# A change to a kernel

A Trainium2 kernel in Tile. Each change is traced through the code before it is run; then its result is given, and at the end why.

## The inputs

From the reference program:

~~~python
D_MODEL = 1024
BATCH = 1
SEQ = 1024
DEPTH = 1
DEC_BATCH = 8
DEC_SEQ = 4
PAST_LEN = 4096
PAGE_SIZE = 128
N_HEADS_A = 8
N_KV_A = 2
HD_A = 64
GROUP_A = N_HEADS_A // N_KV_A
WINDOW = 128
BLOCK = WINDOW
ROPE_THETA = 500000.0
ROPE_DIM = HD_A // 4
N_HEADS_R = 4
DK_R = 128
DV_R = 256
RET_CHUNK = 128
RET_THETA = 10000.0
D_FF = 3 * D_MODEL
CONV_W = 3
EPS = 1e-6
NEG_INF = -1e30
Q_A = N_HEADS_A * HD_A
KV_A = N_KV_A * HD_A
QK_R = N_HEADS_R * DK_R
V_R = N_HEADS_R * DV_R
D_IN = Q_A + 2 * KV_A + 2 * QK_R + 2 * V_R + 2 * D_MODEL
kernel_name = 'hybrid_swa_sink_retention_convffn_step'
_drawn_inputs = setup_inputs
def setup_inputs(seed: int = 0) -> dict:
    key = jax.random.key(seed)
    ks = jax.random.split(key, 20)
    F2 = 2 * D_FF
    def nrm(k, shape, scale):
        return jax.random.normal(k, shape, jnp.float32) * scale
    return {
        'x_prompt': nrm(ks[0], (BATCH, SEQ, D_MODEL), 1.0),
        'x_sample': nrm(ks[1], (DEC_BATCH, DEC_SEQ, D_MODEL), 1.0),
        'cache_k': nrm(ks[2], (DEPTH, DEC_BATCH, WINDOW, N_KV_A, HD_A), 1.0),
        'cache_v': nrm(ks[3], (DEPTH, DEC_BATCH, WINDOW, N_KV_A, HD_A), 1.0),
        'state_ret': nrm(ks[4], (DEPTH, DEC_BATCH, N_HEADS_R, DK_R, DV_R), 0.3),
        'state_conv': nrm(ks[5], (DEPTH, DEC_BATCH, CONV_W - 1, F2), 1.0),
        'w_in': nrm(ks[6], (DEPTH, D_MODEL, D_IN), D_MODEL ** -0.5),
        'attn_sinks': nrm(ks[7], (DEPTH, N_HEADS_A), 0.5),
        'w_a_proj': nrm(ks[8], (DEPTH, Q_A, D_MODEL), Q_A ** -0.5),
        'w_r_proj': nrm(ks[9], (DEPTH, V_R, D_MODEL), V_R ** -0.5),
        'w_o': nrm(ks[10], (DEPTH, D_MODEL, D_MODEL), D_MODEL ** -0.5),
        'g_pre_mix': 1.0 + nrm(ks[11], (DEPTH, D_MODEL), 0.05),
        'g_post_mix': 1.0 + nrm(ks[12], (DEPTH, D_MODEL), 0.05),
        'g_pre_ffn': 1.0 + nrm(ks[13], (DEPTH, D_MODEL), 0.05),
        'g_post_ffn': 1.0 + nrm(ks[14], (DEPTH, D_MODEL), 0.05),
        'w_up': nrm(ks[15], (DEPTH, D_MODEL, F2), D_MODEL ** -0.5),
        'conv_w': nrm(ks[16], (DEPTH, CONV_W, F2), CONV_W ** -0.5),
        'conv_b': nrm(ks[17], (DEPTH, F2), 0.01),
        'w_down': nrm(ks[18], (DEPTH, D_FF, D_MODEL), D_FF ** -0.5),
    }
def setup_inputs(seed=0):
    import zlib
    import numpy as np
    out = dict(_drawn_inputs(seed))
    spreads = {}
    factors = {'attn_sinks': 22.64, 'conv_b': 6.899}
    for name, (base, spread) in spreads.items():
        noise = np.random.default_rng([zlib.crc32(name.encode()), seed]).standard_normal(out[name].shape)
        drawn = base * np.exp(spread * noise) if base else spread * noise
        out[name] = __import__('jax').numpy.asarray(drawn.astype(out[name].dtype))
    for name, factor in factors.items():
        out[name] = (out[name] * factor).astype(out[name].dtype)
    return out
~~~

## The kernel

This version passes the check below. Parts that the changes do not touch are left out, as marked.

~~~python
import itertools
import numpy as np
from contextlib import ExitStack
import concourse.bass as bass
import concourse.tile as tile
from concourse import mybir
from concourse.masks import make_identity
F32 = mybir.dt.float32
F32R = mybir.dt.float32r
U32 = mybir.dt.uint32
AF = mybir.ActivationFunctionType
ALU = mybir.AluOpType
AX = mybir.AxisListType
PSUM = bass.MemoryType.PSUM
DRAM = bass.MemoryType.DRAM
P = 128
D = 1024
KD = D // P
SEQ = 1024
NB = 8
DB, DS = 8, 4
NS = DB * DS
T = NS + SEQ
SMP = 8
CHUNKS = [(0, 288), (288, 384), (672, 384)]
CTILES = [(8, 0, 1), (2, 3, 4), (5, 6, 7)]
LCHUNKS = [(0, 416), (416, 384), (800, 256)]
LTILES = [(8, 0, 1, 2), (3, 4, 5), (6, 7)]
PAST = 4096
DFF = 3072
F2 = 2 * DFF
NPAIR = DFF // P
SLICE = 4
EPS = 1e-6
NEG = -1e30
Q0, K0, V0, QR0, KR0, VR0, GR0, GA0, GM0 = (
    0, 512, 640, 768, 1280, 1792, 2816, 3840, 4864)
GAMMA = [1.0 - 2.0 ** (-5 - h) for h in range(4)]
DK_SCALE = 128.0 ** -0.5
def rows(tt):
    return NS if tt == SMP else P
def cols(tt):
    return slice(0, NS) if tt == SMP else slice(NS + P * tt, NS + P * tt + P)
def constants():
    f = np.float32
    pos = np.concatenate([np.tile(PAST + np.arange(DS), DB), np.arange(SEQ)]).astype(f)
    half = 8
    inv = (f(1) / np.power(500000.0, np.arange(half) / half).astype(f)).astype(f)
    ang = (pos[None, :] * inv[:, None]).astype(f)
    ca, sa = np.cos(ang).astype(f), np.sin(ang).astype(f)
    acos, asin = np.concatenate([ca, ca]), np.concatenate([-sa, sa])
    lin = np.concatenate([np.arange(63, dtype=f) * f(1 / 63), np.ones(1, f)])
    ang = (f(1) / np.power(1e4, lin.astype(np.float64)).astype(f)).astype(f)
    ang = np.repeat(ang, 2)
    th = (pos[None, :] * ang[:, None]).astype(f)
    rcos, rsin = np.cos(th).astype(f), np.sin(th).astype(f)
    rsin[0::2] *= f(-1)
    i = np.arange(P)
    up = np.zeros((P, 2, P), np.uint32)
    up[:, :, :] = (i[None, None, :] > i[:, None, None])
    tri = np.zeros((P, 1, P), f)
    tri[:, 0, :] = i[:, None] <= i[None, :]
    smask = np.full((P, T), NEG, f)
    dmask = np.zeros((P, 4, 2, P), f)
    oeps = np.ones((P, 2, 4), f)
    kdec = np.zeros((P, 2, 4), f)
    bm = np.zeros((P, DB), f)
    for b in range(DB):
        for t in range(DS):
            for g in range(4):
                r = g * NS + b * DS + t
                smask[r, b * P + t + 1:(b + 1) * P] = 0
                smask[r, DB * P + DS * b:DB * P + DS * b + t + 1] = 0
                bm[r, b] = 1
    for h in range(4):
        g = np.float64(GAMMA[h])
        dmask[:, h, 0, :] = np.where(i[:, None] <= i[None, :],
                                     (g ** -(i + 1.0) * DK_SCALE)[:, None], 0)
        oeps[:, 0, h] = EPS * g ** (-2.0 * (i + 1.0))
        kdec[:, 0, h] = g ** (127.0 - i) * DK_SCALE
        t = i % DS
        oeps[:, 1, h] = EPS * g ** (-2.0 * (t + 1.0))
        kdec[:, 1, h] = g ** (3.0 - t) * DK_SCALE
        for r in range(P):
            j = r % NS
            dmask[r, h, 1, j:(j // DS + 1) * DS] = g ** -(j % DS + 1.0) * DK_SCALE
    return dict(acos=acos, asin=asin, rcos=rcos, rsin=rsin, up=up, tri=tri, smask=smask,
                dmask=dmask, oeps=oeps, kdec=kdec, bm=bm)
A_SHUF = [i + 8 if i < 8 else (i - 8 if i < 16 else i) for i in range(32)]
R_SHUF = [i ^ 1 for i in range(32)]
NPRE = 3
N_T = 16
NGA = 2
NGR = 4
NG1 = 1
NLAST = 2
A11, A12, A22, S1, S2, S3, S4 = range(7)
PORD = (A11, A12, S2, S3, A22, S1, S4)
HW = T // 4
ROWS_A22 = [(0, NS), (NS, P), (NS + P, HW - NS - P), (2 * HW + 8, P), (2 * HW + 8 + P, P)]
ROWS_S4 = [(HW, P), (HW + P, P), (2 * HW - 8, 16)]
LASTP = [(0, 136, [(3 * HW, 8), (3 * HW + 8, P)]), (136, 128, [(3 * HW + 136, P)])]
NU = 6 * DB
UW = NU + 2 + SEQ
def trunk(ctx, tc, I, O):
    nc = tc.nc
    mult, add, sub = ALU.mult, ALU.add, ALU.subtract
    V, S, G, TE = nc.vector, nc.scalar, nc.gpsimd, nc.tensor
    ld, st = nc.sync, nc.gpsimd
    def pool(name, bufs=1, stack=None, side="right", **kw):
        if stack is not None:
            kw.update(side=side, reuse_waits="tile")
        return (stack or ctx).enter_context(tc.tile_pool(name=name, bufs=bufs, **kw))
    w_in, w_up, w_down = I["w_in"][0], I["w_up"][0], I["w_down"][0]
    w_o, w_a, w_r = I["w_o"][0], I["w_a_proj"][0], I["w_r_proj"][0]
    xp, xs_in = I["x_prompt"][0], I["x_sample"].rearrange("b t d -> (b t) d")
    dram = pool("dram", space=DRAM)
    gm_d = dram.tile([2 * KD, P, T], F32, name="gm_d")
    a_d = dram.tile([KD, P, T], F32, name="a_d")
    z_d = dram.tile([4, P, 7, 2, HW], F32, name="z_d")
    r_d = dram.tile([4, 1, P, KD, 2 * P], F32, name="r_d")
    new_d = dram.tile([2, NS, P], F32, name="new_d")
    qk_d = dram.tile([4, 2, P, T], F32, name="qk_d")
    gr_d = dram.tile([4, 2, P, T], F32, name="gr_d")
    b12_d = dram.tile([2, P, 4, HW], F32, name="b12_d")
    v_d = dram.tile([4, NB + 1, P, 256], F32, name="v_d")
    x2_d = dram.tile([NB + 1, P, D], F32, name="x2_d")
    h_d = dram.tile([NPAIR, P, T], F32, name="h_d")
    t_d = dram.tile([NPAIR // 2, P, 4, 2, HW], F32, name="t_d")
    s_d = dram.tile([4, 3, P, KD, 2 * P], F32, name="s_d")
    cst = pool("cst")
    sml = pool("sml", 4)
    wraw = pool("wraw", 2)
    wsp = pool("wsp", 3)
    x_stack, t_stack, ps_stack, tr_stack, at_stack = (ExitStack() for _ in range(5))
    xpool = pool("xpool", stack=x_stack, side="left")
    tpool = pool("tpool", N_T, stack=t_stack, side="left")
    def ppool(name, bufs, stack):
        return pool(name, bufs, stack=stack, side="left", space=PSUM)
    def small_pools():
        return [ppool(n, b, ps_stack) for n, b in (("pmm", 2), ("pa", 3), ("pb", 2), ("pc1", 1))]
    pmm, pa, pb, pc1 = small_pools()
    def TT(name, shape=(P, T), dt=F32):
        return tpool.tile(list(shape), dt, name=name, tag="T")
    gt_stack, rt_stack, ph_stack = ExitStack(), ExitStack(), ExitStack()
    gpool = pool("gpool", 2, stack=gt_stack)
    rpool = pool("rpool", 3, stack=rt_stack)
    def RT(name):
        return rpool.tile([P, 384], F32, name=name, tag="rope")
    def GT(name):
        return gpool.tile([P, 384], F32, name=name, tag="stage")
    def pin(ins):
        tc.keep_in_program_order(ins)
    PIN = [False]
    def pinned(ins):
        if PIN[0]:
            pin(ins)
    def psum(pl, tag, dt=F32):
        return pl.tile([P, 512], dt, name="ps_" + tag, tag=tag)
    def ps_mm():
        return psum(pmm, "mm")
    def ps_a(dt=F32):
        return psum(pa, "a", dt)
    def ps_b(dt=F32):
        return psum(pb, "b", dt)
    def ps_c(dt=F32):
        return psum(pc1, "c", dt)
    def ps_8(j=0):
        return psum(p8, "mt"[j])
    def ps_t():
        return ps_8(1)
    ident = cst.tile([P, P], F32, name="ident")
    make_identity(nc, ident)
    mhalf = cst.tile([P, 16], F32, name="mhalf")
    G.memset(mhalf, -0.5)
    X = (xpool.tile([P, KD, T], F32R, name="xh"), xpool.tile([P, KD, T], F32R, name="xl"))
    def f32(ap):
        return ap.bitcast(F32)
    def ew(eng, out, in0, in1, op):
        if eng is V:
            pinned(V.scalar_tensor_tensor(out=out, in0=in0, scalar=1.0, in1=in1, op0=mult, op1=op))
        else:
            eng.tensor_tensor(out=out, in0=in0, in1=in1, op=op)
    def split(hi, lo, src, eng=None):
        pinned(S.copy(out=hi, in_=src))
        ew(eng or V, lo, src, f32(hi), sub)
    def weights(k, n, parts, where=None, eng=None, later=None):
        raw = wraw.tile([P, k, n], F32, name="w_raw", tag="raw")
        for dst, src in parts:
            ld.dma_start(out=dst(raw), in_=src)
        if where is not None:
            tag = {"tag": "T"} if where is tpool else {"bufs": 2}
            hi = where.tile([P, k, n], F32R, name="w_hiT", **tag)
            lo = where.tile([P, k, n], F32R, name="w_loT", **tag)
        else:
            hi = wsp.tile([P, k, n], F32R, name="w_hi", tag="hi")
            lo = wsp.tile([P, k, n], F32R, name="w_lo", tag="lo")
        if later is not None:
            later.append(lambda: pinned(S.copy(out=hi, in_=raw)))
            later.append(lambda: ew(eng or V, lo, raw, f32(hi), sub))
            return hi, lo
        S.copy(out=hi, in_=raw)
        ew(eng or V, lo, raw, f32(hi), sub)
        return hi, lo
    def wcols(w, c0, n, r0=0, k=KD, **kw):
        src = w[r0:r0 + k * P, c0:c0 + n].rearrange("(k p) n -> p k n", p=P)
        return weights(k, n, [(lambda r: r, src)], **kw)
    def mm3(ps, wh, wl, xh, xl, start, stop, **kw):
        TE.matmul(ps, wh, xh, start=start, stop=False, **kw)
        TE.matmul(ps, wh, xl, start=False, stop=False, **kw)
        TE.matmul(ps, wl, xh, start=False, stop=stop, **kw)
    def sample_cols(t):
        for i in range(2):
            G.tensor_copy(out=t[:, :, NS * i:NS * i + NS], in_=X[i][:, :, 0:NS])
    def actX(k, c0, n):
        return X[0][:, k, c0:c0 + n], X[1][:, k, c0:c0 + n]
    def gemm_chunk(w, act, c0, n, nk=KD, n0=0, ps=None):
        wh, wl = w
        ps = ps_mm() if ps is None else ps
        for k in range(nk):
            xh, xl = act(k, c0, n)
            mm3(ps[:, :n], wh[:, k, n0:n0 + P], wl[:, k, n0:n0 + P], xh, xl, k == 0, k == nk - 1)
        return ps[:, :n]
    def gemm(w, act, evac, nk=KD, n0=0):
        for ci, (c0, n) in enumerate(CHUNKS):
            evac(ci, c0, n, gemm_chunk(w, act, c0, n, nk, n0))
    def rsqrt_mean(ss, n, r, c, eps=EPS):
        ms = sml.tile([P, 16], F32, name="ms")
        pinned(V.tensor_scalar(out=ms[:r, :c], in0=ss, scalar1=1.0 / n, scalar2=eps, op0=mult, op1=add))
        rs = sml.tile([P, 16], F32, name="rs")
        G.tensor_tensor(out=rs[:r, :c], in0=ms[:r, :c], in1=mhalf[:r, :c], op=ALU.pow)
        return rs[:r, :c]
    def quad_sums(w, d, m, pt, kk, q):
        q = q[:, :, :2 * P]
        for u in range(2):
            r0, c0 = 1024 * pt + 512 * kk, (m + 4 * u) * P
            pin(ld.dma_start(out=q[:, :, u * P:u * P + P],
                             in_=w[r0:r0 + 512, c0:c0 + P].rearrange("(k p) n -> p k n", p=P)))
        a11, a12, a21, a22 = (q[:, r::2, u * P:u * P + P] for u in range(2) for r in range(2))
        ew(V, a22, a21, a22, add)
        ew(V, a21, a11, a21, sub)
        ew(V, a11, a22, a11, sub)
        ew(V, a12, a12, a11, sub)
        st.dma_start(out=d[m, pt, :, 4 * kk:4 * kk + 4], in_=q)
    def down_sums(n, q):
        quad_sums(w_down, s_d, n // 6, n // 2 % 3, n % 2, q)
    def quad_weights(raw, w, d, p, c, pt):
        for e in range(2):
            m = 2 * c + e
            if p in (A11, A12, A22):
                v = w[1024 * pt:1024 * pt + 1024].rearrange("(k r p) n -> r p k n", r=2, p=P)
                src = v[p != A11, :, :, (m + 4 * (p == A22)) * P:(m + 4 * (p == A22) + 1) * P]
            else:
                r, u = {S2: (0, 0), S4: (1, 0), S3: (0, 1), S1: (1, 1)}[p]
                src = d[m, pt, :, r::2, u * P:u * P + P]
            ld.dma_start(out=raw[:, 4 * e:4 * e + 4], in_=src)
        hi = wsp.tile([P, KD, P], F32R, name="w_hi", tag="hi")
        lo = wsp.tile([P, KD, P], F32R, name="w_lo", tag="lo")
        split(hi, lo, raw)
        return hi, lo
    NSPL = [0]
    wx = {}
    def w_split(src, eng):
        NSPL[0] += 1
        if NSPL[0] % 7 == 0:
            t = wx["sum"].tile([P, 8, P], F32R, name="w7x")
        else:
            t = wsp.tile([P, 8, P], F32R, name="w7", tag=("hi", "lo")[NSPL[0] % 7 % 2])
        S.copy(out=t[:, 0:4], in_=src)
        ew(eng, t[:, 4:8], src, f32(t)[:, 0:4], sub)
        return t
    NRAW = [0]
    def pair_weights(w, c0, c1):
        r = []
        for c in (c0, c1):
            NRAW[0] += 1
            raw = (wx["raw"] if NRAW[0] % 3 == 0 else wraw).tile([P, KD, P], F32, name="w_raw", tag="raw")
            ld.dma_start(out=raw, in_=w[:, c:c + P].rearrange("(k p) n -> p k n", p=P))
            r.append(raw)
        return r[0][:, 0:4], r[0][:, 4:8], r[1][:, 0:4], r[1][:, 4:8]
    def pair_split(ws):
        a11, a12, a21, a22 = ws
        s1, s2 = [wx["sum"].tile([P, 4, P], F32, name="s%d" % q) for q in range(2)]
# ... lines 284 to 294 left out
    def quad(j, r, half, a, b):
        c = (2 * j + half) * HW
        return [f32(x)[:, 4 * r:4 * r + 4, c + a:c + b] for x in X]
    def combos(j, a, b, tiles):
        b11, b12, b21, b22 = (quad(j, r, half, a, b) for r in range(2) for half in range(2))
        t2, t3, t = [x[:, :, a:b] for x in tiles]
        ew(V, t3, b22[0], b12[0], sub)
        ew(V, t, b22[1], b12[1], sub)
        ew(V, t3, t3, t, add)
        ew(V, t2, t3, b11[0], add)
        ew(V, t2, t2, b11[1], add)
        ew(V, t, b21[0], t2, sub)
        ew(V, t, t, b21[1], add)
    def t1(j, out, t2, eng):
        b22 = quad(j, 1, 1, 0, HW)
        ew(eng, out, b22[0], t2, sub)
        ew(eng, out, out, b22[1], add)
    def b12_X(j):
        c = (2 * j + 1) * HW
        return X[0][:, 0:4, c:c + HW], X[1][:, 0:4, c:c + HW]
    def xop(ex, p, j, k):
        if (p, j) in ex:
            return ex[p, j][0][:, k], ex[p, j][1][:, k]
        r, half = {A11: (0, 0), A12: (1, 0), S1: (0, 1), S4: (1, 1)}[p]
        c = (2 * j + half) * HW
        return X[0][:, 4 * r + k, c:c + HW], X[1][:, 4 * r + k, c:c + HW]
    def seven(ws, ex, bank, dst, evict, after=None, prime=False):
        banks = {}
        def product(p, j, t):
            b, first = {A11: (0, True), A12: (0, False), S2: (1, False), S3: (1, False),
                        A22: (1, False), S1: (2, True), S4: (2, False)}[p]
            if (j, b) not in banks:
                banks[j, b] = bank(j, b)[:, :HW]
                if b == 1:
                    if prime:
                        TE.matmul(banks[j, 1], t[:, 0], xop(ex, p, j, 0)[0], start=True, stop=True)
                    S.copy(out=banks[j, 1], in_=banks[j, 0])
            ps = banks[j, b]
            for k in range(4):
                xh, xl = xop(ex, p, j, k)
                mm3(ps, t[:, k], t[:, 4 + k], xh, xl, first and k == 0, k == 3,
                    skip_group_check=not first)
            c12, c22 = dst(0, j, 1), dst(1, j, 1)
            if p == S2:
                S.copy(out=c12, in_=ps)
            elif p == A12:
                evict(0, j, 0, ps)
            elif p == S3:
                S.copy(out=c22, in_=ps)
                V.tensor_tensor(out=c22, in0=banks[j, 2], in1=c22, op=add)
            elif p == A22:
                evict(1, j, 0, ps)
            elif p == S4:
                V.tensor_tensor(out=c12, in0=ps, in1=c12, op=add)
        for p, t in zip((A11, S1, S2, A12, S3, A22, S4), ws):
            for j in range(2):
                product(p, j, t)
            if after is not None:
                after(p)
    def project_v(h, xs8, eng):
        wv = [wcols(w_in, VR0 + 256 * h, 256, 512 * i, 4) for i in range(2)]
        for tt in list(range(NB)) + [SMP]:
            ps = ps_mm()[:, :256]
            c = cols(tt)
# ... lines 359 to 367 left out
            if tt == SMP:
                S.copy(out=t, in_=ps[32:64])
                V.tensor_tensor(out=t, in0=ps[0:32], in1=t, op=add)
            elif eng is V:
                V.tensor_copy(out=t, in_=ps)
            else:
                S.copy(out=t, in_=ps)
            st.dma_start(out=v_d[h, tt, :rows(tt)], in_=t)
    def load_x(dst, tt):
        return ld.dma_start(out=dst, in_=xs_in if tt == SMP else xp[tt * P:(tt + 1) * P, :])
    def to_X(src, tt, psf, qs=None):
        n, c = rows(tt), cols(tt)
        per = min(KD, 512 // n)
        for q in range(KD // per) if qs is None else qs:
            ps = psf()
            for k in range(per):
                TE.transpose(ps[:, k * n:(k + 1) * n],
                             src[:, (per * q + k) * P:(per * q + k + 1) * P], ident[:n, :n])
            v = ps[:, :per * n].rearrange("p (k t) -> p k t", k=per)
            split(X[0][:, per * q:per * q + per, c], X[1][:, per * q:per * q + per, c], v)
    def bcast(vec, name):
        t = TT(name, (P, D))
        ld.dma_start(out=t, in_=vec.partition_broadcast(P))
        return t
    def rope(ps, c0, n, mask, cosT, sinT, out):
        sh = RT("sh")
        V.stream_shuffle(sh[:, :n], ps, mask)
        t1 = RT("t1") if out is None else out
        V.tensor_tensor(out=t1[:, :n], in0=ps, in1=cosT[:, c0:c0 + n], op=mult)
        V.tensor_tensor(out=sh[:, :n], in0=sh[:, :n], in1=sinT[:, c0:c0 + n], op=mult)
        V.tensor_tensor(out=t1[:, :n], in0=t1[:, :n], in1=sh[:, :n], op=add)
        return t1[:, :n]
    def norm_load(tt):
        xt = (TT("xt", (P, D)) if tt in (SMP, 0, 1) else p0.tile([P, D], F32, name="xt", bufs=2))[:rows(tt)]
        pin(load_x(xt, tt))
        return xt
    def norm_square(xt):
        n = xt.shape[0]
        xn = p0.tile([P, D], F32, name="xn", bufs=3)[:n]
        ss = sml.tile([P, 1], F32, name="ss")[:n]
        pinned(S.activation(xn, xt, AF.Square, accum_out=ss))
        return xn, ss
    def norm_scale(xn, xt, r, g, n=slice(0, D)):
        pinned(V.scalar_tensor_tensor(out=xn[:, n], in0=xt[:, n], scalar=r, in1=g, op0=mult, op1=mult))
    def norm_in(tt, xt=None):
        n = rows(tt)
        xt = norm_load(tt) if xt is None else xt
        xn, ss = norm_square(xt)
        norm_scale(xn, xt, rsqrt_mean(ss, D, n, 1), g_pre[:n])
        PIN[0] = False
        to_X(xn, tt, ps_a)
    attp = pool("attp", 1, stack=at_stack)
    p0 = pool("p0", 1, stack=ph_stack)
    g_row = p0.tile([1, D], F32, name="g_row")
    one = p0.tile([1, P], F32, name="one")
# ... lines 423 to 426 left out
    g_pre = p0.tile([P, D], F32, name="g_pre")
# ... lines 428 to 431 left out
    kv8 = attp.tile([P, 2, 2, P], F32, name="kv8")
    kT8 = attp.tile([P, NS], F32, name="kT8")
    qs8 = attp.tile([P, 2, 4, NS], F32, name="qs8")
# ... lines 435 to 469 left out
    def q_weights(j, **kw):
        def src(c0):
            return w_in[:, c0:c0 + 64].rearrange("(k p) n -> p k n", p=P)
        return weights(KD, P, [(lambda r: r[:, :, 0:64], src(64 * j)),
                               (lambda r: r[:, :, 64:128], src(256 + 64 * j))], **kw)
    def ev_q(j):
        def ev(ci, c0, n, ps):
            t = rope(ps, c0, n, A_SHUF, acos, asin, None)
            for v in range(2):
                a, b = halves[v], halves[1 - v]
                q = qS[j][v]
                S.activation(q[a, c0:c0 + n], t[a], AF.Copy, scale=0.125)
                V.scalar_tensor_tensor(out=q[b, c0:c0 + n], in0=t[a], scalar=0.125,
                                       in1=f32(q[a, c0:c0 + n]), op0=mult, op1=sub)
                if ci == 0:
                    S.activation(qs8[a, v, j, :], t[a, 0:NS], AF.Copy, scale=0.125)
        return ev
    def ev_gm(m):
        def ev(ci, c0, n, ps):
            t = GT("gstage")[:, :n]
            S.copy(out=t, in_=ps)
            st.dma_start(out=gm_d[m, :, c0:c0 + n], in_=t)
        return ev
# ... lines 493 to 506 left out
    def gain(hf):
        pin(S.copy(out=g_pre[:, hs[hf]], in_=gps[hf]))
# ... lines 509 to 540 left out
    def AT(name, shape, dt=F32, **kw):
        return ap.tile(list(shape), dt, name=name, **kw)
# ... lines 543 to 565 left out
    def attn_pair(jp, blk):
# ... lines 567 to 581 left out
        negm = sml.tile([P, 4], F32, name="negm")
        V.tensor_reduce(out=negm, in_=comb, axis=AX.X, op=ALU.max, negate=True)
        den = sml.tile([P, 4], F32, name="den")
# ... lines 585 to 597 left out
            for s in range(2):
                V.tensor_tensor(out=pc[:, s], in0=f32(ph[:, s]), in1=tri.broadcast_to([P, 4, P]), op=mult)
        po = ps_c().rearrange("p (v g q) -> p v g q", v=2, g=2)
        tmp = AT("pvt", (P, 2, P))
        for v in range(2):
            ops = [(vS[v][:, blk - 1, :], ph), (dS[v][:, blk - 1, :], pc)] if blk else [(vS[v][:, 0, :], ph)]
            for i, (w, pr) in enumerate(ops):
                for s in range(2):
                    TE.matmul(po[:, v], w, pr[:, s, 2 * v:2 * v + 2, :],
                              start=i == 0 and s == 0, stop=i == len(ops) - 1 and s == 1)
            a, b = halves[v], halves[1 - v]
            S.copy(out=tmp[a], in_=po[b, v])
            V.tensor_tensor(out=tmp[a], in0=po[a, v], in1=tmp[a], op=add)
        for jj in range(2):
            split(qS[2 * jp + jj][0][:, c], qS[2 * jp + jj][1][:, c], tmp[:, jj])
    for j in range(2, 4):
        qS.append([TT("qS%d%d" % (j, v), dt=F32R) for v in range(2)])
    for blk in range(NB):
        attn_pair(0, blk)
    for m in range(NG1):
        gemm(wcols(w_in, GA0 + m * P, P), actX, ev_gm(m))
    for j in (2, 3):
        gemm(q_weights(j), actX, ev_q(j))
    for blk in range(NB):
        attn_pair(1, blk)
    for m in range(NG1, NGA):
        gemm(wcols(w_in, GA0 + m * P, P), actX, ev_gm(m))
    smask, cvt, ckT = TT("smask"), TT("cvt", (P, DB, P)), TT("ckT", (P, DB * P))
    ld.dma_start(out=smask, in_=I["smask"])
    ld.dma_start(out=cvt, in_=I["cache_v"][0].rearrange("b r k d -> r b (k d)"))
    ld.dma_start(out=ckT, in_=I["ckT"])
    o8 = AT("o8", (P, P), tag="o8")
    pT9 = AT("pT9", (P, P), tag="pvt")
    G.memset(pT9, 0.0)
    for v in range(2):
        sc = TT("sc", (P, T + 1))
        lq = qs8[:, v].rearrange("p g t -> p (g t)")
        for c0, n, rhs in ((0, 512, ckT[:, 0:512]), (512, 512, ckT[:, 512:]), (SEQ, NS, kT8)):
            ps = ps_a()
            TE.matmul(ps[:, :n], lq, rhs, start=True, stop=True)
            V.tensor_tensor(out=sc[:, c0:c0 + n], in0=ps[:, :n], in1=smask[:, c0:c0 + n], op=add)
        G.tensor_copy(out=sc[:, T:], in_=sinkc[:, v:v + 1])
        negm = sml.tile([P, 1], F32, name="negm8")
        V.tensor_reduce(out=negm, in_=sc, axis=AX.X, op=ALU.max, negate=True)
        den = sml.tile([P, 4], F32, name="den")[:, :1]
        S.activation(sc, sc, AF.Exp, bias=negm, accum_out=den)
        V.reciprocal(out=den, in_=den)
        V.tensor_scalar(out=sc, in0=sc, scalar1=den, scalar2=None, op0=mult)
        pT = AT("pT", (P, DB, P), tag="pc", bufs=2)
        for q in range(2):
            ps = ps_b()
            for i in range(4):
                TE.transpose(ps[:, i * P:(i + 1) * P], sc[:, (4 * q + i) * P:(4 * q + i + 1) * P], ident)
            S.copy(out=pT[:, 4 * q:4 * q + 4, :], in_=ps.rearrange("p (b q) -> p b q", q=P))
        ps = ps_b()
        TE.transpose(ps[:NS, :P], sc[:, SEQ:T], ident)
        S.copy(out=pT9[:NS, :], in_=ps[:NS, :P])
        a = halves[v]
        po = ps_c()
        for b in range(DB):
            TE.matmul(po[a, :P], cvt[:, b, a], pT[:, b, :], start=b == 0, stop=False)
        TE.matmul(po[a, :P], kv8[:, 1, 1, a], pT9, start=False, stop=True)
        S.copy(out=o8[a], in_=po[a, :P])
    for j in range(4):
        split(qS[j][0][:, 0:NS], qS[j][1][:, 0:NS], o8[:, NS * j:NS * j + NS])
    x8v = AT("x8v", (P, KD, 2 * NS), F32R, tag="ph", bufs=2)
    sample_cols(x8v)
    for h in range(2):
        project_v(h, x8v, V)
    ph_stack.close()
    at_stack.close()
    p2 = pool("p2", 1, stack=ph_stack)
    wx["sum"] = wx["raw"] = p2
    def SG(name):
        return p2.tile([P, T], F32, name=name, tag="stg", bufs=5)
    def quarters(t):
        return t.rearrange("p (k x) -> p k x", k=4)
    rcos, rsin = TT("rcos"), TT("rsin")
    ld.dma_start(out=rcos, in_=I["rcos"])
    ld.dma_start(out=rsin, in_=I["rsin"])
    def actA(k, c0, n):
        return qS[k][0][:, c0:c0 + n], qS[k][1][:, c0:c0 + n]
    def attn_proj(mm):
        def src(r0):
            return w_a[r0:r0 + 256, 256 * mm:256 * mm + 256].rearrange("(g d) n -> d g n", d=64)
        w = weights(4, 256, [(lambda r: r[0:64], src(0)), (lambda r: r[64:128], src(256))])
        for half in range(2):
            m = 2 * mm + half
            gt = SG("gm")
            if m < NGA:
                ld.dma_start(out=gt, in_=gm_d[m])
                S.activation(gt, gt, AF.Sigmoid)
            for c0, n in CHUNKS[1:] + CHUNKS[:1]:
                ps = gemm_chunk(w, actA, c0, n, 4, half * P)
                if m < NGA:
                    V.tensor_tensor(out=gt[:, c0:c0 + n], in0=ps, in1=gt[:, c0:c0 + n], op=mult)
                else:
                    S.copy(out=gt[:, c0:c0 + n], in_=ps)
            st.dma_start(out=(a_d if m < NGA else gm_d)[m], in_=gt)
    ex1 = {}
    def x_sums(j):
        b12 = b12_X(j)
        sv = quarters(SG("sv"))
        ew(V, sv, f32(b12[0]), f32(b12[1]), add)
        st.dma_start(out=b12_d[j], in_=sv)
        t2, t3, t = tiles = [quarters(SG("ts")) for _ in range(3)]
        combos(j, 0, HW, tiles)
        u1 = quarters(SG("ts"))
        t1(j, u1, t2, V)
        split(*b12, u1)
        for p, src in ((S2, t2), (S3, t3), (A22, t)):
            ex1[p, j] = [TT("ex", (P, 4, HW), F32R) for _ in range(2)]
            split(*ex1[p, j], src)
    attn_proj(0)
    attn_proj(1)
    x_sums(0)
    attn_proj(2)
    attn_proj(3)
    x_sums(1)
    ps_stack.close()
    p6 = ppool("p6", 1, ps_stack)
    def in_bank(j, b):
        return psum(p6, "j%db%d" % (j, b))
    def post_qk(h):
        def post(out):
            for i, o in enumerate(out):
                sh = SG("sh")
                V.stream_shuffle(sh, o, R_SHUF)
                ew(V, o, o, rcos, mult)
                ew(V, sh, sh, rsin, mult)
                ew(V, o, o, sh, add)
                st.dma_start(out=qk_d[h, i], in_=o)
        return post
    def post_gate(h):
        def post(out):
            for e, o in enumerate(out):
                S.activation(o, o, AF.Silu)
                st.dma_start(out=gr_d[h, e], in_=o)
        return post
    def post_ga(m0):
        def post(out):
            for m, o in enumerate(out, m0):
                y = SG("ya")
                ld.dma_start(out=y, in_=gm_d[m])
                S.activation(o, o, AF.Sigmoid)
                ew(V, o, o, y, mult)
                st.dma_start(out=a_d[m], in_=o)
        return post
    def post_gm(m0):
        def post(out):
            for m, o in enumerate(out, m0):
                st.dma_start(out=gm_d[KD + m], in_=o)
        return post
    pairs = []
    for h in range(4):
        pairs += [(QR0 + P * h, KR0 + P * h, post_qk(h)),
                  (GR0 + 256 * h, GR0 + 256 * h + P, post_gate(h))]
    pairs += [(GA0 + m * P, GA0 + m * P + P, post_ga(m)) for m in range(NGA, KD, 2)]
    pairs += [(GM0 + m * P, GM0 + m * P + P, post_gm(m)) for m in range(0, NGR, 2)]
    def in_ahead(n):
        ws = pair_split(pair_weights(w_in, *pairs[n][:2]))
        return itertools.chain([next(ws) for _ in range(NPRE)], ws)
    def in_pair(ws, first):
        out = [SG("pair") for _ in range(2)]
        def dst(u, j, half):
            c = (2 * j + half) * HW
            return out[u][:, c:c + HW]
        seven(ws, ex1, in_bank, dst, lambda u, j, half, ps: S.copy(out=dst(u, j, half), in_=ps),
              prime=first)
        return out
    ws = in_ahead(0)
    for n, (_, _, post) in enumerate(pairs):
        out = in_pair(ws, n == 0)
        if n + 1 < len(pairs):
            ws = in_ahead(n + 1)
        post(out)
        if n < 8:
            quad_sums(w_r, r_d, n // 2, 0, n % 2, quarters(SG("q")))
        elif n < 12:
            down_sums(12 + n, quarters(SG("q")))
    for j in range(2):
        sv = quarters(SG("sv"))
        ld.dma_start(out=sv, in_=b12_d[j])
        split(*b12_X(j), sv)
    ps_stack.close()
    pmm, pa, pb, pc1 = small_pools()
    for nm in "kv":
        pin(st.dma_start(out=O[nm + "_sample"][0].rearrange("b r k d -> b r (k d)")[:, 0:P - DS, :],
                         in_=I["cache_" + nm][0].rearrange("b r k d -> b r (k d)")[:, DS:P, :]))
    ph_stack.close()
    rp = pool("rp", 1, stack=ph_stack)
    def ST(name, shape, dt=F32, **kw):
        return rp.tile(list(shape), dt, name=name, **kw)
    oeps = ST("oeps", (P, 2, 4))
    kdec = ST("kdec", (P, 2, 4))
    bm = ST("bm", (P, DB))
    for nm, t in (("oeps", oeps), ("kdec", kdec), ("bm", bm)):
        ld.dma_start(out=t, in_=I[nm])
    xs8 = ST("xs8", (P, KD, 2 * NS), F32R)
    sample_cols(xs8)
    q8 = ST("q8", (P, 2 * NS * (DB + 1)), F32R)
    G.memset(f32(q8), 0.0)
    QD = 2 * NS + DS
    q8d = [q8[:, NS * i:NS * i + QD * DB].rearrange("p (b x) -> p b x", x=QD)[:, :, 0:DS]
           for i in range(2)]
    def rep(a):
        return a.rearrange("p (o t) -> p o t", o=1).broadcast_to([P, 4, NS])
    def halves_of(t):
        return t.rearrange("p (j x c) -> p j x c", j=2, x=2)
    def z_sums(h, z, j):
        (b11, b12), (b21, b22) = ([halves_of(t)[:, j, x] for x in range(2)] for t in z)
        t1, t2, t3, t4 = (q[:, i] for q in (TT("zt", (P, 4, HW)),) for i in range(4))
        ew(V, t1, b12, b11, sub)
        ew(V, t3, b22, b12, sub)
        ew(V, t2, b22, t1, sub)
        ew(V, t4, b21, t2, sub)
        for i, t in enumerate((t1, t2, t3, t4)):
            st.dma_start(out=z_d[h, :, 3 + i, j], in_=t)
    gates = {}
    def ret_head(h):
        gL, gS = float(GAMMA[h] ** 128), float(GAMMA[h] ** 4)
        dm = ST("dm", (P, 2, P), bufs=2)
        ld.dma_start(out=dm, in_=I["dmask"][:, h])
        qr, kr = TT("qr"), TT("kr")
        for i, t in enumerate((qr, kr)):
            ld.dma_start(out=t, in_=qk_d[h, i])
        r8 = ST("r8", (P, 2, P), bufs=2)
        for i, t in enumerate((qr, kr)):
            S.copy(out=r8[:, i, :].rearrange("p (o t) -> p o t", o=4), in_=rep(t[:, 0:NS]))
        gt = gates[h] = [TT("gate%d" % e) for e in range(2)]
        for e in range(2):
            ld.dma_start(out=gt[e], in_=gr_d[h, e])
        def finish(o, tt):
            n, c = rows(tt), cols(tt)
            ssq = sml.tile([P, 1], F32, name="ss")[:n]
            junk = ST("junk_r", (P, 256), mybir.dt.bfloat16)[:n]
            S.activation(junk, o, AF.Square, accum_out=ssq)
            r = rsqrt_mean(ssq, 256, n, 1, oeps[:n, int(tt == SMP), h:h + 1])
            src, o = o, ST("o", (P, 256), tag="o", bufs=3)[:n]
            V.tensor_scalar(out=o, in0=src, scalar1=r, scalar2=None, op0=mult)
            ps = ps_c()
            for e in range(2):
                TE.transpose(ps[:, e * P:e * P + n], o[:, e * P:(e + 1) * P], ident[:n, :n])
            for e in range(2):
                V.tensor_tensor(out=gt[e][:, c], in0=ps[:, e * P:e * P + n], in1=gt[e][:, c], op=mult)
        vs = ST("vs8", (P, 256), tag="o", bufs=3)[:NS]
        ld.dma_start(out=vs, in_=v_d[h, SMP, :NS])
        v8 = ST("v8", (P, 256), F32R, bufs=2)
        S.copy(out=v8[0:32], in_=vs)
        S.copy(out=v8[64:96], in_=vs)
        V.tensor_tensor(out=v8[32:64], in0=vs, in1=f32(v8)[0:32], op=sub)
        V.tensor_tensor(out=v8[96:128], in0=vs, in1=f32(v8)[0:32], op=sub)
        ps = ps_a()
        TE.matmul(ps[:, :P], r8[:, 1, :], r8[:, 0, :], start=True, stop=True)
        TE.transpose(ps[:, P:2 * P], r8[:, 1, :], ident)
        t8 = ST("t8", (P, 2, P), tag="o", bufs=3)
        V.tensor_tensor(out=t8[:, 0], in0=ps[:, :P], in1=dm[:, 1], op=mult)
        S.mul(t8[:, 1], ps[:, P:2 * P], kdec[:, 1, h:h + 1])
        h8 = ST("h8", (P, 2, P), F32R)
        S.copy(out=h8[:, 0:2], in_=t8)
        V.tensor_tensor(out=h8[64:, 0:2], in0=t8[64:], in1=f32(h8)[64:, 0:2], op=sub)
        split(*q8d, r8[:, 0, 0:NS].rearrange("p (b t) -> p b t", t=DS))
        po = ps_b()[:2 * NS, :256]
        TE.matmul(po, h8[:, 0, 0:2 * NS], v8, start=True, stop=False)
        for bb in range(0, DB, 4):
            s0 = TT("s0", (P, 4, 256))
            ld.dma_start(out=s0, in_=I["state_ret"][0, bb:bb + 4, h].rearrange("b k e -> k b e"))
            s0s = [TT("s0s", (P, 4, 256), F32R) for _ in range(2)]
            split(*s0s, s0)
            for b in range(4):
                q = q8[:, 2 * NS * (bb + b):2 * NS * (bb + b + 1)]
                for s in range(2):
                    TE.matmul(po, q, s0s[s][:, b], start=False, stop=bb + b == DB - 1 and s == 1)
            for b2 in range(0, 4, 2):
                pk = ps_a()
                for b in range(2):
                    kb = ST("kb", (P, P), F32R, bufs=2)
                    V.tensor_scalar(out=kb, in0=f32(h8)[:, 1], scalar1=bm[:, bb + b2 + b:bb + b2 + b + 1],
                                    scalar2=None, op0=mult)
                    TE.matmul(pk[:, 256 * b:256 * b + 256], kb, v8, start=True, stop=True)
                sb = s0[:, b2:b2 + 2]
                V.scalar_tensor_tensor(out=sb, in0=sb, scalar=gS,
                                       in1=pk.rearrange("p (b e) -> p b e", b=2), op0=mult, op1=add)
            st.dma_start(out=O["ret_sample"][0, bb:bb + 4, h].rearrange("b k e -> k b e"), in_=s0)
        os8 = ST("os8", (P, 256), tag="o", bufs=3)[:NS]
        S.copy(out=os8, in_=po[NS:2 * NS])
        V.tensor_tensor(out=os8, in0=po[0:NS], in1=os8, op=add)
        finish(os8, SMP)
        yield
        state = sts = None
        for tt in range(NB):
            c = cols(tt)
            vt = TT("vt", (P, 4, 256), F32R)
            raw, vh, vl = f32(vt)[:, 2], vt[:, 0], vt[:, 1]
            ld.dma_start(out=raw, in_=v_d[h, tt])
            split(vh, vl, raw)
            ps = ps_a()
            TE.matmul(ps[:, :P], kr[:, c], qr[:, c], start=True, stop=True)
            TE.transpose(ps[:, P:2 * P], kr[:, c], ident)
            s32 = ST("s32", (P, P), bufs=2)
            V.tensor_tensor(out=s32, in0=ps[:, :P], in1=dm[:, 0], op=mult)
            sT = ST("sT", (P, 2, P), F32R, bufs=2)
            split(sT[:, 0], sT[:, 1], s32)
            kt = ST("kt", (P, 2, P), F32R, bufs=2)
            S.mul(kt[:, 0], ps[:, P:2 * P], kdec[:, 0, h:h + 1])
            V.scalar_tensor_tensor(out=kt[:, 1], in0=ps[:, P:2 * P], scalar=kdec[:, 0, h:h + 1],
                                   in1=f32(kt)[:, 0], op0=mult, op1=sub)
            po = ps_b()[:, :256]
            mm3(po, sT[:, 0], sT[:, 1], vh, vl, True, tt == 0)
            if tt:
                qs = ST("qs", (P, 2, P), F32R, bufs=2)
                split(qs[:, 0], qs[:, 1], qr[:, c])
                mm3(po, qs[:, 0], qs[:, 1], sts[:, 0], sts[:, 1], False, True)
            pk = ps_a()[:, :256]
            mm3(pk, kt[:, 0], kt[:, 1], vh, vl, True, True)
            ns_ = ST("state", (P, 256), bufs=4)
            if tt:
                V.scalar_tensor_tensor(out=ns_, in0=state, scalar=gL, in1=pk, op0=mult, op1=add)
            else:
                V.tensor_copy(out=ns_, in_=pk)
            state = ns_
            if tt < NB - 1:
                sts = ST("sts", (P, 2, 256), F32R, bufs=2)
                split(sts[:, 0], sts[:, 1], state)
            else:
                st.dma_start(out=O["ret_prompt"][0, 0, h], in_=state)
            finish(po, tt)
            if tt in (4, NB - 1):
                z_sums(h, gt, tt // 5)
            yield
        he, ho = (halves_of(t) for t in gt)
        if h < 3:
            st.dma_start(out=z_d[h, :, 0], in_=he[:, :, 0])
            st.dma_start(out=z_d[h, :, 1], in_=ho[:, :, 0])
        st.dma_start(out=z_d[h, :, 2], in_=ho[:, :, 1])
    for h in (0, 2):
        both = [ret_head(h), ret_head(h + 1)]
        for _ in range(NB + 2):
            for g in both:
                next(g, None)
        if h == 0:
            for v in (2, 3):
                project_v(v, xs8, S)
    ZP = [(r, j, half) for j in range(2) for half in range(2) for r in range(2)]
    ZN = [0, 1, 2, 3, 4, 5, 6, 7, 0, 1, 2, 3, 6, 7]
    def z_place(n):
        r, j, half = ZP[ZN[n]]
        c = (2 * j + half) * HW
        return [x[:, 4 * r:4 * r + 4, c:c + HW] for x in X]
    def load_z(n, raw):
        if n >= 2 * len(PORD):
            return
        p, j = PORD[n // 2], n % 2
        op = {A11: 0, A12: 1, S4: 2, S1: 3, S2: 4, S3: 5, A22: 6}[p]
        nk = 3 if p in (A11, A12) else 4
        ins = st.dma_start(out=raw[:, :nk], in_=z_d[:nk, :, op, j].rearrange("k p c -> p k c"))
        if n < 4:
            pin(ins)
        split(*(x[:, :nk] for x in z_place(n)), raw[:, :nk])
        if nk == 3:
            split(*(x[:, 3] for x in z_place(n)), halves_of(gates[3][op])[:, j, 0])
    for m in range(NGR, KD - NLAST):
        gemm(wcols(w_in, GM0 + m * P, P), actX, ev_gm(KD + m))
    wlast = [wcols(w_in, GM0 + m * P, P) for m in range(KD - NLAST, KD)]
# ... lines 962 to 975 left out
    def load_zt(n):
        load_z(n, tr.tile([P, 4, HW], F32, name="t%d" % (n % 3)))
    for n in range(4, 8):
        load_zt(n)
    def merge(m, half):
        ga = [gpool.tile([P, 2, HW], F32, name=q) for q in ("g_in", "a_in")]
        for t, d in zip(ga, (gm_d[KD + m], a_d[m])):
            ld.dma_start(out=t, in_=halves_of(d)[:, :, half])
        S.activation(ga[0], ga[0], AF.Sigmoid)
        v = halves_of(Gr[m])[:, :, half]
        V.tensor_tensor(out=v, in0=v, in1=ga[0], op=mult)
        V.tensor_tensor(out=v, in0=v, in1=ga[1], op=add)
    def z_done(p, m, j, ps):
        c11, c12, c21, c22 = (halves_of(Gr[m + 4 * u])[:, j, x] for u in range(2) for x in range(2))
        if p == A11:
            S.copy(out=c22, in_=ps)
        elif p == A12:
            S.copy(out=c11, in_=ps)
        elif p == S2:
            V.tensor_tensor(out=c12, in0=ps, in1=c22, op=add)
        elif p in (S3, S1):
            V.tensor_tensor(out=c22, in0=ps, in1=c22, op=add)
        elif p == A22:
            V.tensor_tensor(out=c21, in0=ps, in1=c22, op=add)
        else:
# ... lines 1001 to 1004 left out
    def merged_to_X(half):
        for j in range(2):
            c = (2 * j + half) * HW
            for k in range(KD):
                split(X[0][:, k, c:c + HW], X[1][:, k, c:c + HW], Gr[k][:, c:c + HW])
    def z_weights(n):
        return quad_weights(wraw.tile([P, KD, P], F32, name="w_raw", tag="raw"), w_r, r_d, PORD[n // 2],
                            n % 2, 0)
    wo, zb = [], {}
    wnext = z_weights(0)
    for pi, p in enumerate(PORD):
        first = p not in (A12, S3, S4)
        for c in range(2):
            hi, lo = wnext
            if 2 * pi + c + 1 < 2 * len(PORD):
                wnext = z_weights(2 * pi + c + 1)
            for e in range(2):
# ... lines 1022 to 1043 left out
    raws = {j: [tr.tile([P, 4, HW], F32, name="t%d" % q) for q in range(3)] for j in range(1)}
    for tt in [0, 4, SMP, 1, 2, 3, 5, 6, 7]:
# ... lines 1046 to 1051 left out
        s2 = sml.tile([P, 2], F32, name="s2")[:r_]
# ... lines 1053 to 1077 left out
        s1 = sml.tile([P, 1], F32, name="ss")[:r_]
# ... lines 1079 to 1091 left out
    u3p.tile([P, 208], F32, name="below_u", bufs=1)
    fup = pool("fup", 2, stack=f_stack, side="left")
    ex = {(p, j): [e[:, i] for e in (epool.tile([P, 2, 4, HW], F32R, name="ex%d%d" % (p, j), tag="ex"),) for i in range(2)]
          for p, j in ((S2, 0), (S3, 0), (A22, 0), (S2, 1), (S3, 1), (A22, 1))}
    wx["sum"], wx["raw"] = wsum, u3p
    def extra(j, a, b):
        t2, t3, t = [x[:, :, a:b] for x in raws[j]]
        for p, src in ((S2, t2), (S3, t3), (A22, t)):
            split(ex[p, j][0][:, :, a:b], ex[p, j][1][:, :, a:b], src)
    fconst = fcp.tile([P, 1056], F32, name="fconst")
# ... lines 1102 to 1106 left out
    def smp(a):
        return a.rearrange("p (b t) -> p b t", t=DS)
    def u_dst(u, g, j, half):
        a = (2 * j + half) * HW
        return u[:, g, NU + 2 + max(a - NS, 0):NU + 2 + a + HW - NS]
    def u_tile(i):
        u = fup.tile([P, 2, UW], F32, name="u_ext")
        us = u[:, :, :NU].rearrange("p g (b x) -> p g b x", x=6)
        G.memset(u[:, :, NU:NU + 2], 0.0)
        for g in range(2):
            G.tensor_copy(out=us[:, g, :, 0:2], in_=csn[:, g, i, :].rearrange("p (b w) -> p b w", w=2))
        return u, us
    def evict(u, us, g, j, half, ps):
        if j == half == 0:
            S.copy(out=us[:, g, :, 2:6], in_=smp(ps[:, :NS]))
            ps = ps[:, NS:]
        S.copy(out=u_dst(u, g, j, half), in_=ps)
    ahead = {}
    def prepare(i):
        ws = pair_split(pair_weights(w_up, i * P, (NPAIR + i) * P))
        u, us = u_tile(i)
        ahead[i] = itertools.chain([next(ws) for _ in range(NPRE)], ws), u, us
    def pair(i):
        ws, u, us = ahead.pop(i)
        def after(p):
            for n in LOADS.get(p, ()):
                load_h(n)
        seven(ws, ex, lambda j, b: ps_8(j), lambda g, j, half: u_dst(u, g, j, half),
              lambda g, j, half, ps: evict(u, us, g, j, half, ps), after if i == NPAIR - 1 else None)
        return u, us
    XS = []
# ... lines 1138 to 1142 left out
    NH = 6 * len(PORD)
    def load_h(n):
# ... lines 1145 to 1154 left out
        raw = tr.tile([P, 4, HW], F32, name="t%d" % (n % 3))[:, :nk]
# ... lines 1156 to 1160 left out
    def conv(i, u, us):
# ... lines 1162 to 1165 left out
        for g in range(2):
            c = fp.tile([P, T], F32, name="c_out", bufs=3)
# ... lines 1168 to 1185 left out
        st.dma_start(out=h_d[i], in_=cs[1])
        g = hprev.pop()
        t23, t41 = (tr.tile([P, 4, HW], F32, name="t%d" % q) for q in range(2))
        ew(V, t41[:, 2:], g[:, :, 1], g[:, :, 0], sub)
# ... lines 1190 to 1195 left out
    def eight(i):
        u, us = u_tile(i)
        for g in range(2):
            w = wcols(w_up, (g * NPAIR + i) * P, P)
            for j in range(2):
                for half in range(2):
                    ps = gemm_chunk(w, actX, (2 * j + half) * HW, HW, ps=ps_8(j))
                    evict(u, us, g, j, half, ps)
        return u, us
    plain = [eight(0)]
    extra(0, 0, HW)
    raws[1] = [tr.tile([P, 4, HW], F32, name="t%d" % q) for q in range(3)]
    tmp = fp.tile([P, T], F32, name="c_out", bufs=3).rearrange("p (k x) -> p k x", k=4)
# ... lines 1209 to 1216 left out
    LOADS = {A11: (0, 1), S1: (2, 3), A12: (4, 5), S4: (6, 7)}
# ... lines 1218 to 1220 left out
    for i in range(len(plain), NPAIR):
# ... lines 1222 to 1227 left out
        if i < NPAIR - 2:
            down_sums(i - 2, tr.tile([P, 4, HW], F32, name="t2"))
        done = u
    def down_weights(p, c, pt):
        raw = (wraw if p == A11 and c == 0 else fd).tile([P, KD, P], F32, name="w_raw", tag="raw", bufs=2 if p == A11 and c == 0 else 4)
        return quad_weights(raw, w_down, s_d, p, c, pt)
# ... lines 1234 to 1242 left out
    acc = {m: fd.tile([P, T], F32, name="acc%d" % m) for m in (4, 5, 6, 7, 0, 1, 2, 3)}
    def load_x2(r0, n):
        x2 = fd.tile([P, D], F32, name="x2", bufs=3)[:n]
        src = x2_d[SMP, :NS] if r0 == 0 else x2_d.rearrange("t p d -> (t p) d")[r0 - NS:r0 - NS + n]
        ld.dma_start(out=x2, in_=src)
        return x2
    def final(r0, n, x2, end=False):
        dst = ys if r0 == 0 else O["y_prompt"][0, r0 - NS:r0 - NS + n]
        y = fp.tile([P, D], F32, name="y", tag="c_out", bufs=3)[:n]
        s2 = sml.tile([P, 2], F32, name="s2")[:n]
# ... lines 1253 to 1272 left out
    def norm(n, end=False):
        for _ in range(n):
            i = rdone[0]
            rdone[0] += 1
            final(*rws[i], x2s[i], end)
            if i + 3 < len(rws):
                x2s.append(load_x2(*rws[i + 3]))
    def C(m, u, j, half):
        c = (2 * j + half) * HW
        return acc[m + 4 * u][:, c:c + HW]
    def finish(p, m, j, ps):
        c12, c22 = C(m, 0, j, 1), C(m, 1, j, 1)
        if p == A11:
            S.copy(out=c22, in_=ps)
        elif p == A12:
            S.copy(out=C(m, 0, j, 0), in_=ps)
        elif p == S2:
            V.tensor_tensor(out=c12, in0=ps, in1=c22, op=add)
        elif p in (S3, S1):
            V.tensor_tensor(out=c22, in0=ps, in1=c22, op=add)
        elif p == A22:
            V.tensor_tensor(out=C(m, 1, j, 0), in0=ps, in1=c22, op=add)
        if p in (S1, S4):
# ... lines 1296 to 1313 left out
    for pi, p in enumerate(PORD[:-1]):
        if p == A22:
            g_pf = fd.tile([P, D], F32, name="g_pf")
            ld.dma_start(out=g_pf, in_=I["g_post_ffn"][0].partition_broadcast(P))
            x2s += [load_x2(*r) for r in rws[:3]]
        for c in range(2):
            for pt in range(3):
                products(p, c, pt, range(2), w=wfirst.pop(0) if wfirst else None)
                for j in range(2 if c else 0):
                    load_h(6 * pi + 2 * pt + j + 8)
            if p == S1:
                norm(2)
    for j in range(2):
        for c in range(2):
# ... lines 1328 to 1331 left out
            if j == c == 0:
                norm(1)
            elif j == 0:
                norm(1)
            else:
                norm(2)
    ws = [products(S4, 1, pt, (1,), (0,)) for pt in range(3)]
    for a, n, r in LASTP:
# ... lines 1340 to 1342 left out
        V.tensor_tensor(out=c12, in0=banks[1, 1, 1], in1=c12, op=add)
        norm(len(r), end=True)
    fr_stack.close()
    tr_stack.close()
# ... lines 1347 to 1349 left out
_INS = ["x_prompt", "x_sample", "cache_k", "cache_v", "state_ret", "state_conv", "w_in",
        "attn_sinks", "w_a_proj", "w_r_proj", "w_o", "g_pre_mix", "g_post_mix", "g_pre_ffn",
        "g_post_ffn", "w_up", "conv_w", "conv_b", "w_down"]
_OUTS = [("y_prompt", (1, 1024, 1024)), ("y_sample", (8, 4, 1024)),
# ... lines 1354 to 1357 left out
def build(arrays):
    import concourse.bacc as bacc
    nc = bacc.Bacc("TRN2", target_bir_lowering=False, num_devices=1)
    ins = {k: nc.dram_tensor("in_" + k, a.shape, mybir.dt.from_np(a.dtype),
                             kind="ExternalInput").ap() for k, a in arrays.items()}
    outs = {k: nc.dram_tensor("out_" + k, s, F32, kind="ExternalOutput").ap() for k, s in _OUTS}
    with tile.TileContext(nc, schedule_with_timeline_sim=True) as tc:
        with ExitStack() as ctx:
            trunk(ctx, tc, ins, outs)
    return nc
def lay_in(inputs):
    a = {k: np.ascontiguousarray(inputs[k]) for k in _INS}
    w = np.concatenate([a.pop("conv_w")[0], a.pop("conv_b")])
    a["cwT"] = np.ascontiguousarray(w.reshape(4, 2, NPAIR, P).transpose(3, 1, 0, 2).reshape(P, 192))
    c = a.pop("state_conv")[0].reshape(2 * DB, 2, NPAIR, P)
    a["ctxT"] = np.ascontiguousarray(c.transpose(3, 1, 2, 0).reshape(P, 768))
    a["ckT"] = np.ascontiguousarray(a["cache_k"][0].transpose(2, 3, 0, 1).reshape(P, DB * P))
    a.update(constants())
    return a
def lay_out(got):
    got["conv_prompt"] = got["conv_pT"].reshape(P, 2, F2 // P).transpose(1, 2, 0).reshape(1, 1, 2, F2)
    got["conv_sample"] = (got["conv_sT"].reshape(P, F2 // P, 2 * DB).transpose(2, 1, 0)
                          .reshape(1, DB, 2, F2))
    return tuple(np.ascontiguousarray(got[k]) for k in
                 ("y_prompt", "y_sample", "k_prompt", "v_prompt", "ret_prompt", "conv_prompt",
                  "k_sample", "v_sample", "ret_sample", "conv_sample"))
def kernel(**inputs):
    from concourse.bass_utils import run_bass_kernel_spmd
    arrays = lay_in(inputs)
    nc = build(arrays)
    r = run_bass_kernel_spmd(nc, [{"in_" + k: a for k, a in arrays.items()}], core_ids=[0])
    return lay_out({k: r.results[0]["out_" + k] for k, _ in _OUTS})
~~~

## The check

Each version is built for the chip and then run in the instruction-level simulator with its race detector on. The run must end, and the outputs must be finite and agree with the reference within bounds. A version can fail by a data race, a semaphore race, a deadlock, NaN or inf, wrong values, a read of memory that it has not written, or a refusal by the build. The simulator fills memory that was never written with NaN and refuses most reads of bytes that still belong to an earlier tile. Tile gives a tile its slot at its first write; tiles of one tag take their slots in the order in which the code first writes them, while other ready work may be reordered; a deadlock over slots is found when the kernel is built.

## Change 1, to the kernel above

~~~diff
--- before.py
+++ after.py
@@ -90,9 +90,9 @@
 R_SHUF = [i ^ 1 for i in range(32)]
 NPRE = 3
 N_T = 16
-NGA = 2
-NGR = 4
-NG1 = 1
+NGA = 6
+NGR = 0
+NG1 = 3
 NLAST = 2
 A11, A12, A22, S1, S2, S3, S4 = range(7)
 PORD = (A11, A12, S2, S3, A22, S1, S4)
~~~

### Trace

1. The single hunk, three constants.
- `NGA` 2 to 6: plain gemms into `gm_d[m]`, the `m < NGA` branches of `attn_proj`, the `post_ga` pairs; touches `gm_d`, `a_d`, tag "stg".
- `NGR` 4 to 0: the `post_gm` pairs and `range(NGR, KD - NLAST)`; touches `gm_d[KD + m]`, `X`.
- `NG1` 1 to 3: splits the GA gemms around `attn_pair(1, blk)`.
- Derived: `len(pairs)`, which feeds `if n < 8` / `elif n < 12`; touches `r_d`, `s_d`.

2. GA gates. `range(NG1)` writes `gm_d[0..2]` and `range(NG1, NGA)` writes `gm_d[3..5]` through `ev_gm(m)`, over chunks 288+384+384 = 1056 = T. Is every read covered? `attn_proj` with m = 0..5 loads `gm_d[m]`, applies Sigmoid, multiplies, stores `a_d[m]`. With m = 6, 7 it copies the projection and stores `gm_d[6]`, `gm_d[7]`. `range(6, 8, 2)` gives `post_ga(6)` alone, which loads `gm_d[6]`, `gm_d[7]` and stores `a_d[6]`, `a_d[7]`. All eight `a_d` blocks have a writer before `merge`.

3. Do the plain GA gemms read an intact `X`? `x_sums` overwrites part of `X` with `split(*b12, u1)`, but that call comes after `attn_proj(0)` and `attn_proj(1)`, later in program order than both gemm loops, and Tile tracks the write-after-read. The gemms see the original operand.

4. Slots for the extra gemms. Each takes one `wraw` "raw" tile, one "hi" and one "lo" tile of `wsp`, three `ps_mm` tiles and three "stage" tiles. Each is released by readers inside the same gemm: the split, `mm3`, `S.copy`, `st.dma_start`. No tile is held from one gemm to the next, so more trips make no slot cycle. No new tag or shape appears, so space is unchanged.

5. GM gates. `range(0, 0, 2)` is empty: no `post_gm` pair. `range(0, 6)` now writes `gm_d[8..13]` by `ev_gm(KD + m)`, after `split(*b12_X(j), sv)` has restored `X` from `b12_d`. `wlast` still covers m = 6, 7; its use is in lines 962 to 975, left out. Indices 8..13 are inside `[2 * KD, P, T]`.

6. Pair count. Before: 8 + len(range(2, 8, 2)) + len(range(0, 4, 2)) = 8 + 3 + 2 = 13, n = 0..12. After: 8 + 1 + 0 = 9, n = 0..8. Trips n = 0..7 still call `quad_sums(w_r, r_d, n // 2, 0, n % 2, ...)`, so `r_d[0..3]` is written in both halves. Before, n = 8..11 called `down_sums(20..23)`. Now only n = 8 exists, giving `down_sums(20)`. Are 21, 22, 23 issued elsewhere?

7. The other caller: `if i < NPAIR - 2: down_sums(i - 2, ...)`. The largest i is 21, giving argument 19. The smallest argument is `len(plain) - 2`. The printed `plain = [eight(0)]` has length 1, which would give -1. A length of 2 gives 0..19, twenty calls, which with 20..23 make the 24 = 4·3·2 pieces of `s_d`; lines 1209 to 1220 are left out, and the upper bound 19 holds for any length. No printed line issues 21..23.

8. What those calls wrote, by `d[m, pt, :, 4 * kk:4 * kk + 4]` with m = n // 6, pt = n // 2 % 3, kk = n % 2:
- 20: `s_d[3, 1, :, 0:4]`, still written.
- 21: `s_d[3, 1, :, 4:8]`, dropped.
- 22: `s_d[3, 2, :, 0:4]`, dropped.
- 23: `s_d[3, 2, :, 4:8]`, dropped.
The DMAs and Vector sums that go with these calls had no other printed consumer than readers of `s_d`.

9. Readers. `down_weights` calls `quad_weights(raw, w_down, s_d, p, c, pt)`, with `m = 2 * c + e` and `src = d[m, pt, :, r::2, u * P:u * P + P]` for S1..S4. `products` is left out, but the loop runs `c in range(2)`, `pt in range(3)`. A11 and A12 read `w_down` directly. For S2, (r, u) = (0, 0): c = 0 reads m = 0, 1; c = 1, pt = 0 reads `s_d[2, 0]` and `s_d[3, 0]` (calls 18, 19), written. At c = 1, pt = 1, e = 1 the DMA reads k = 0, 2, 4, 6 of `s_d[3, 1]`; k = 4, 6 have no writer. At pt = 2 nothing of `s_d[3, 2]` is written. `s_d` is its own tile in the `dram` pool under its own name, so these are never-written bytes, NaN-filled, not an earlier tile's.

10. Path of the NaN. It lands in `raw[:, 6:8]`, then `split(hi, lo, raw)` copies it to `hi` and `lo`, the matmuls carry it into PSUM, and `finish` adds it into `acc[3]` and `acc[7]`. From there the final norm spreads it along rows of `y_prompt` and `y_sample`.

11. Weighing. Steps 2 to 5 close; no build refusal or deadlock shows. The missing `s_d` pieces are read on every schedule. The event is a read of unwritten DRAM, which could be labelled as such. But the simulator is stated to refuse bytes of an earlier tile and only to fill unwritten memory with NaN, so the DMA should go through. The forecast is NaN, first at the S2 weight split for c = 1, pt = 1.

Verdict before the run: it produces NaN or inf (chance of passing: 3 in 100).

### Result

The version produced NaN or inf.

~~~text
NonfiniteError: s_d_69 has 32768 nan elements, 50%
~~~

## Trying a fix

Step 9 found this: `s_d_69` is the DRAM tile `s_d`, and the S2 read of `s_d[3, 1]` spans 128·4·128 = 65536 elements, of which k = 4, 6 give the 32768 NaN, 50%. Calls 21, 22 and 23 must be issued, whatever `len(pairs)` is.

~~~diff
--- before.py
+++ after.py
@@ -776,4 +776,6 @@
         elif n < 12:
             down_sums(12 + n, quarters(SG("q")))
+    for n in range(len(pairs), 12):
+        down_sums(12 + n, quarters(SG("q")))
     for j in range(2):
         sv = quarters(SG("sv"))
~~~

With nine pairs the new loop runs n = 9, 10, 11 and issues calls 21, 22, 23, so with call 20 the last four pieces of `s_d` are written before `down_weights` reads them. The three `q` tiles reuse tag "stg" and are released by their stores, so no space is added and no slot cycle shows. The risk is a changed schedule around the pinned loads, or wrong values that the NaN hid; both look small. Chance of passing: 91 in 100.

The patched version passed the check.

The pass confirms that issuing calls 21 to 23 cures the fault, with all three constants of the change kept; the patched version was not run on a chip. Those three calls now follow the pair loop instead of lying between its trips, so that interleaving is given up. The `if n < 8` branch still needs eight pairs, and a shorter list would leave `r_d` unfilled. That the half-unwritten read was S2's is likely, since `products` is left out.

## Why change 1 failed

The rule comes from the code: the calls to `down_sums` in the pair loop ride on its index through `elif n < 12`, so all of them are issued only if `pairs` has at least 12 entries. Nothing ties the length of `pairs` to that bound. The old constants protected these lines, because they gave 13 pairs.

On a chip (not run) the down projection would use leftover HBM bytes as weights.

The trace in hindsight. Steps 6, 8 and 9 decided it: the pair count, the dropped calls and the rows of `s_d` that they left unwritten.

Step 11 missed the place: it put the first NaN "at the S2 weight split". The message names the DRAM operand itself, so the NaN was likely reported at the load, before any split. The same step's "so the DMA should go through" then likely failed as well. The path in step 10 was not seen to run.

The first message covers one half-unwritten load, which fits the missing call 21. It does not cover `s_d[3, 2]`, so the loss of calls 22 and 23 rests on the count in steps 6 to 8. The patched version issued all three at once, so its pass does not test them apart. Step 7 rested on left-out lines for the length of `plain`, and steps 5, 9 and 10 leaned on the unseen use of `wlast`, `products` and the final norm.

To carry over. When a tuning constant changes the length of a list such as `pairs`, recount every side job keyed to that loop's index (`n < 8`, `n < 12`), and match each piece of the scratch tensor it fills against the later reads.
